# A change to a kernel

A Trainium2 kernel in Tile. Each change is traced through the code before it is run; then its result is given, and at the end why.

## The inputs

From the reference program:

~~~python
D_MODEL = 2048
BATCH = 1
SEQ = 512
DEPTH = 1
CHUNK = 64
N_META = 16
HEAD_DIM = 128
D_ATTN = D_MODEL // 2
ATTN_HEADS = D_ATTN // HEAD_DIM
POOL_WINDOWS = (2, 4, 8, 16)
N_POOL_GROUPS = len(POOL_WINDOWS)
D_POOL = D_MODEL // 2
POOL_GROUP_DIM = D_POOL // N_POOL_GROUPS
D_FF = 11 * D_MODEL // 4
CONV_WIDTH = 3
Q_BLOCK = 128
EPS = 1e-6
SPLIT_SIZES = (D_ATTN, D_ATTN, D_ATTN, ATTN_HEADS, D_POOL, D_MODEL, D_MODEL)
SPLIT_IDX = tuple(int(i) for i in np.cumsum(SPLIT_SIZES)[:-1])
D_IN = sum(SPLIT_SIZES)
F_OFF = 3 * D_ATTN
kernel_name = 'hybrid_fox_pool_convffn'
_drawn_inputs = setup_inputs
def setup_inputs(seed: int = 0) -> dict:
    key = jax.random.key(seed)
    ks = jax.random.split(key, 18)
    f32 = jnp.float32
    nrm = lambda k, shape, s: jax.random.normal(k, shape, f32) * s
    gain = lambda k, n: jnp.ones((DEPTH, n), f32) + nrm(k, (DEPTH, n), 0.02)
    b_in = nrm(ks[4], (DEPTH, D_IN), 0.02)
    f_bias = jax.random.uniform(ks[5], (DEPTH, ATTN_HEADS), f32, 1.0, 5.0)
    b_in = b_in.at[:, F_OFF:F_OFF + ATTN_HEADS].add(f_bias)
    return {
        'x': nrm(ks[0], (BATCH, SEQ, D_MODEL), 1.0),
        'meta_tokens': nrm(ks[1], (N_META, D_MODEL), 1.0),
        'mix_pre_g': gain(ks[2], D_MODEL),
        'w_in': nrm(ks[3], (DEPTH, D_MODEL, D_IN), D_MODEL ** -0.5),
        'b_in': b_in,
        'w_attn_o': nrm(ks[6], (DEPTH, D_ATTN, D_MODEL), D_ATTN ** -0.5),
        'pool_w': nrm(ks[7], (DEPTH, N_POOL_GROUPS, POOL_GROUP_DIM, POOL_GROUP_DIM), POOL_GROUP_DIM ** -0.5),
        'pool_scale': jnp.ones((DEPTH, D_POOL), f32) + nrm(ks[8], (DEPTH, D_POOL), 0.1),
        'w_pool_o': nrm(ks[9], (DEPTH, D_POOL, D_MODEL), D_POOL ** -0.5),
        'w_out': nrm(ks[10], (DEPTH, D_MODEL, D_MODEL), D_MODEL ** -0.5),
        'mix_post_g': gain(ks[11], D_MODEL),
        'ffn_pre_g': gain(ks[12], D_MODEL),
        'w_ffn_up': nrm(ks[13], (DEPTH, D_MODEL, 2 * D_FF), D_MODEL ** -0.5),
        'ffn_conv_w': nrm(ks[14], (DEPTH, CONV_WIDTH, 2 * D_FF), CONV_WIDTH ** -0.5),
        'ffn_conv_b': nrm(ks[15], (DEPTH, 2 * D_FF), 0.02),
        'w_ffn_down': nrm(ks[16], (DEPTH, D_FF, D_MODEL), D_FF ** -0.5),
        'ffn_post_g': gain(ks[17], D_MODEL),
    }
def setup_inputs(seed=0):
    import zlib
    import numpy as np
    out = dict(_drawn_inputs(seed))
    spreads = {}
    factors = {'mix_pre_g': 2.981,
     'mix_post_g': 3.519,
     'ffn_pre_g': 3.493,
     'ffn_conv_b': 3.475,
     'ffn_post_g': 4.884}
    for name, (base, spread) in spreads.items():
        noise = np.random.default_rng([zlib.crc32(name.encode()), seed]).standard_normal(out[name].shape)
        drawn = base * np.exp(spread * noise) if base else spread * noise
        out[name] = __import__('jax').numpy.asarray(drawn.astype(out[name].dtype))
    for name, factor in factors.items():
        out[name] = (out[name] * factor).astype(out[name].dtype)
    return out
~~~

## The kernel

This version passes the check below.

~~~python
from contextlib import ExitStack
import concourse.bass as bass
import concourse.tile as tile
from concourse import mybir
from concourse._compat import with_exitstack
F32 = mybir.dt.float32
F32R = mybir.dt.float32r
AF = mybir.ActivationFunctionType
OP = mybir.AluOpType
AX = mybir.AxisListType
PSUM = bass.MemoryType.PSUM
DRAM = bass.MemoryType.DRAM
RAW, HI, LO = 6, 4, 4
LOOK = 3
NOUT = 6
P = 128
D = 2048
KT = D // P
META = 16
SEQ = 512
L = META + SEQ
T0 = META - 2
NT = L - T0
NA = 258
NB = 256
HB = T0 + NA
H2 = L - NA
XN = L // 2
HK = KT // 2
H = 8
DFF = 5632
FT = DFF // P
GRP = 4
NG = FT // GRP
EPS = 1e-6
NF = 64
NEG = -1e30
SCALE = P ** -0.5
C_BIN = 0
C_G = [64, 80, 96, 112]
C_W = 128
C_B = C_W + 3 * 88
C_PS = C_B + 88
C_BF = C_PS + 8
C_N = C_BF + 1
def f32(ap):
    return ap.bitcast(F32)
@with_exitstack
def block(ctx, tc, xT, win, wf, wao, wpw, wpo, wout, wup, wdn, consts, out):
    nc = tc.nc
    ctx.enter_context(tc.manual_schedule())
    act, dve, pool, pe = nc.scalar, nc.vector, nc.gpsimd, nc.tensor
    cp = ctx.enter_context(tc.tile_pool(name="const", bufs=1))
    fp = ctx.enter_context(tc.tile_pool(name="act", bufs=NF))
    wp = ctx.enter_context(tc.tile_pool(name="wts", bufs=2))
    sp = ctx.enter_context(tc.tile_pool(name="small", bufs=4))
    psum = ctx.enter_context(ExitStack())
    dp = ctx.enter_context(tc.tile_pool(name="dram", bufs=1, space=DRAM))
    def F(name, dt=F32, n=L):
        return fp.tile([P, n], dt, name=name, tag="F")
    banks = []
    def psum_banks(name, single):
        psum.close()
        banks[:] = psum.enter_context(tc.tile_pool(name=name, bufs=8, space=PSUM)), single
    def mm_ps(name):
        return banks[0].tile([P, 1024], F32, name=name, tag="mm", bufs=3)
    def s_ps(name):
        return banks[0].tile([P, 512], F32, name=name, tag="s", bufs=banks[1])
    psum_banks("psum", 8)
    cs = cp.tile([P, C_N], F32, name="cs")
    def col(i, n=1):
        return cs[:, i:i + n]
    order = []
    NC = 4
    qkv = [t for h in range(H) for t in (h, 8 + h, 16 + h)]
    xpairs = list(zip(qkv[NC::2], qkv[NC + 1::2]))
    gates = [(32 + i, 33 + i) for i in range(0, 32, 2)]
    for i in range(4):
        xpairs += [(24 + 2 * i, 25 + 2 * i)] + gates[4 * i:4 * i + 4]
    order += [("in", m) for m in qkv[:NC]]
    order += [("pair", ("in", a), ("in", b)) for a, b in xpairs]
    order += [("pw",)] + [("po", j) for j in range(8)] + [("ao", j) for j in range(8)]
    out_steps = [(i, (0, 1)) for i in range(2, NOUT)] + [(i, (0,)) for i in (0, 1)]
    out_steps += [(i, (0,)) for i in range(NOUT, KT)] + [(i, (1,)) for i in (0, 1, *range(NOUT, KT))]
    order += [("out", i) for i, _ in out_steps]
    NH = 6
    KE, KX = 5, 5
    ups = lambda f0, f1: [("up", s * FT + f) for f in range(f0, f1) for s in (0, 1)]
    order += ups(0, NH) * 2
    order += [("pair", ("up", f), ("up", FT + f)) for f in range(NH, FT)]
    order += [("dn", g, m) for g in range(NG) for m in range(4)]
    srcs = {
        "in": lambda m: win[m], "ao": lambda c: wao[c], "pw": lambda: wpw, "po": lambda c: wpo[c],
        "out": lambda m: wout[m], "up": lambda m: wup[m], "dn": lambda g, m: wdn[g, m],
    }
    loads, units, base = [], [], []
    for key in order:
        base.append(len(units))
        if key[0] == "pair":
            at0 = len(loads)
            for src in key[1:]:
                loads += [(srcs[src[0]](src[1]), c) for c in (0, 1024)]
            units += [(i, at0) for i in ("11", "12", "S2", "S1", "S3", "S4", "22")]
        else:
            for c in (0, 1024):
                units.append(("", len(loads)))
                loads.append((srcs[key[0]](*key[1:]), c))
    raws, sources, ready, sums = {}, {}, {}, {}
    at = {"load": 0, "sum": 0, "hi": 0, "lo": 0, "use": 0, "live": 0}
    NU = len(units)
    NL = len(loads)
    def load_next():
        n = at["load"]
        if n < NL:
            src, c = loads[n]
            raw = wp.tile([P, 1024], F32, name="wraw", tag="wraw", bufs=RAW)
            nc.sync.dma_start(raw, src[:, c:c + 1024])
            raws[n] = raw
            at["load"] += 1
            at["live"] += 1
    def raw_of(n):
        while at["load"] <= n:
            load_next()
        return raws.get(n)
    def drop(n):
        del raws[n]
        at["live"] -= 1
    def load_ahead():
        while at["load"] < NL and at["live"] < RAW:
            load_next()
    def make_source():
        i = at["sum"]
        kind, n = units[i]
        if kind == "":
            sources[i] = raw_of(n)
        else:
            a11, a12, a21, a22 = (raw_of(n + j) for j in range(4))
            if kind == "S2":
                for name in ("S1", "S2"):
                    sums[name] = wp.tile([P, 1024], F32, name="wsum", tag="wsum", bufs=2)
                dve.tensor_tensor(sums["S1"], a21, a22, op=OP.add)
                dve.tensor_tensor(sums["S2"], sums["S1"], a11, op=OP.subtract)
            elif kind == "S3":
                dve.tensor_tensor(a21, a11, a21, op=OP.subtract)
                drop(n)
            elif kind == "S4":
                dve.tensor_tensor(a12, a12, sums["S2"], op=OP.subtract)
            sources[i] = {"11": a11, "12": a12, "S3": a21, "S4": a12, "22": a22}.get(kind) or sums[kind]
        at["sum"] += 1
    def make_hi():
        i = at["hi"]
        while at["sum"] <= i:
            make_source()
        ready[i] = [wp.tile([P, 1024], F32R, name="whi", tag="whi", bufs=HI)]
        act.copy(ready[i][0], sources[i])
        at["hi"] += 1
    def make_lo():
        i = at["lo"]
        while at["hi"] <= i:
            make_hi()
        lo = wp.tile([P, 1024], F32R, name="wlo", tag="wlo", bufs=LO)
        dve.tensor_tensor(lo, sources.pop(i), f32(ready[i][0]), op=OP.subtract)
        ready[i].append(lo)
        kind, n = units[i]
        last = {"": 0, "S3": 2, "S4": 1, "22": 3}.get(kind)
        if last is not None:
            drop(n + last)
        at["lo"] += 1
    def prepare(n, ahead=1, ahead2=None):
        n = min(n, NU - 8)
        while at["lo"] < n:
            make_lo()
            for step, d, make in (("sum", 2 * ahead if ahead2 is None else ahead2, make_source), ("hi", ahead, make_hi)):
                if at[step] < min(at["lo"] + d, NU - 8):
                    make()
    def weights(*key, ahead=1):
        n = at["use"]
        assert order[n] == key, (order[n], key)
        at["use"] += 1
        u = base[n]
        prepare(u + (LOOK if ahead else 1), ahead)
        if ahead:
            load_ahead()
        def w(t):
            if t >= 8 and ahead:
                prepare(u + 1 + LOOK)
                load_ahead()
            c = P * (t % 8)
            hi, lo = ready[u + t // 8]
            return hi[:, c:c + P], lo[:, c:c + P]
        return w
    def pair_weights(*key):
        n = at["use"]
        assert order[n] == ("pair", *key), (order[n], key)
        at["use"] += 1
        u = base[n]
        def unit(i):
            prepare(u + i + 1 + LOOK, 0, 1)
            load_ahead()
            hi, lo = ready[u + i]
            return lambda k: (hi[:, P * k:P * (k + 1)], lo[:, P * k:P * (k + 1)])
        return unit
    def last_weights(i):
        at["quarter"] = at.get("quarter", 2 * NL - 16)
        while at["quarter"] < min(2 * NL, 2 * NL - 16 + i + 5):
            q = at["quarter"]
            raw = raw_of(q // 2)[:, 512 * (q % 2):512 * (q % 2 + 1)]
            hi, lo = F("dh", F32R, 512), F("dl", F32R, 512)
            split(raw, hi, lo)
            last_w.append((hi, lo))
            at["quarter"] += 1
            if q % 2:
                drop(q // 2)
            load_ahead()
        return last_w[i]
    last_w = []
    class Side:
        def __init__(self):
            self.gens, self.wait = [], 0.0
        def add(self, gen):
            self.gens.append(gen)
        def tick(self, us):
            if self.gens:
                self.wait -= us
            while self.gens and self.wait <= 0:
                try:
                    self.wait += next(self.gens[0])
                except StopIteration:
                    self.gens.pop(0)
        def finish(self):
            while self.gens:
                self.wait = 0.0
                self.tick(0.0)
    side, side2 = Side(), Side()
    def split(src, hi, lo):
        act.copy(hi, src)
        dve.tensor_tensor(lo, src, f32(hi), op=OP.subtract)
    def mm3(parts, nk, w, x, more=False):
        us = sum(3 * (xs.stop - xs.start) / 2330.0 for _, xs in parts)
        for k in range(nk):
            wh, wl = w(k)
            xh, xl = x(k)
            for j, (a, b) in enumerate(((wh, xh), (wh, xl), (wl, xh))):
                for po, xs in parts:
                    pe.matmul(po, a, b[:, xs], start=k == 0 and j == 0 and not more,
                              stop=k == nk - 1 and j == 2, skip_group_check=more)
            side.tick(us)
            side2.tick(us)
    ones = cp.tile([P, P], F32, name="ones")
    pool.memset(ones, 1.0)
    ident = cp.tile([P, P], F32, name="ident")
    pool.affine_select(ident, ones, [[1, P]], OP.is_equal, 0.0, base=0, channel_multiplier=-1)
    def rstd_from(accs, dst, n):
        a, s = F("rs_a", n=n), F("rs_s", n=n)
        m = n // 2 if n > 512 else n
        for c in (slice(i, i + m) for i in range(0, n, m)):
            ps = s_ps("ps_rs")[:, :m]
            for j, t in enumerate(accs):
                pe.matmul(ps, ones, t[:, c], start=j == 0, stop=j == len(accs) - 1)
            dve.tensor_scalar(a[:, c], ps, 1.0 / D, EPS, op0=OP.mult, op1=OP.add)
        act.activation(s, a, AF.Sqrt)
        dve.reciprocal(dst, s)
        dve.tensor_tensor(s, a, dst, op=OP.mult)
        dve.scalar_tensor_tensor(s, s, -0.5, dst, op0=OP.mult, op1=OP.mult)
        dve.scalar_tensor_tensor(dst, s, 1.5, dst, op0=OP.add, op1=OP.mult)
    FULL = [(slice(248, 512), slice(0, 264)), (slice(512, 776), slice(264, 528))]
    TAIL = [(slice(254, 512), slice(T0, HB)), (slice(512, 768), slice(HB, L))]
    wfr = cp.tile([P, KT * H + KT], F32, name="wfr")
    xr = [F("xr") for _ in range(KT)]
    nc.sync.dma_start(wfr, wf)
    for k in range(KT):
        nc.sync.dma_start(xr[k], xT[k])
        if k in (1, 7, 13, 15):
            load_next()
        if k == 2:
            nc.sync.dma_start(cs, consts)
    warm = sp.tile([P, 1], F32, name="warm", bufs=1)
    dve.memset(warm, 0.0)
    act.activation(warm, warm, AF.Identity)
    wf_s2 = [wp.tile([P, 8, P], F32R, name="wf_s", tag="wlo", bufs=LO) for _ in range(2)]
    wfr3 = wfr[:, :KT * H].rearrange("p (k m) -> p k m", m=H)
    dve.memset(f32(wf_s2[0]), 0.0)
    pool.memset(f32(wf_s2[1]), 0.0)
    def split_f(t):
        src = wfr3[:, 8 * t:8 * t + 8]
        act.copy(wf_s2[t][:, :, 0:H], src)
        dve.tensor_tensor(wf_s2[t][:, :, 32:32 + H], src, f32(wf_s2[t][:, :, 0:H]), op=OP.subtract)
    xb = {}
    def split_x(k, g):
        for parts in (((0, 0, XN), (1, XN, L)) if k < HK else ((2, 0, L),)):
            e, c0, c1 = parts
            if e < 2:
                t = F("xb", F32R)
                hi, lo = t[:, :XN], t[:, XN:]
                xb[e, k] = hi, lo
            else:
                hi, lo = F("xh", F32R), F("xl", F32R)
                for n in range(2):
                    c = slice(XN * n, XN * (n + 1))
                    xb[n, k] = hi[:, c], lo[:, c]
            act.activation(hi, xr[k][:, c0:c1], AF.Identity, scale=g)
            dve.scalar_tensor_tensor(lo, xr[k][:, c0:c1], g, f32(hi), op0=OP.mult, op1=OP.subtract)
    def x_step(pss, w, k):
        for j, (a, b) in enumerate(((0, 0), (0, 1), (1, 0))):
            for e in range(2):
                pe.matmul(pss[e], w[a], xb[e, k][b], start=k == 0 and j == 0, stop=k == KT - 1 and j == 2)
    xacc = [F("acc"), F("acc")]
    sq = {}
    def square_sum(k):
        if k >= 2:
            (pool if k % 2 else dve).tensor_tensor(xacc[k % 2], xacc[k % 2], sq.pop(k), op=OP.add)
    pf, pq = ([s_ps(n)[:, :XN] for _ in range(2)] for n in ("pf", "pq"))
    w_f = lambda k: wf_s2[k // 8][:, k % 8]
    w_q = None
    for k in range(KT):
        g = wfr[:, KT * H + k:KT * H + k + 1]
        if k == 0:
            split_f(0)
        split_x(k, g)
        if k == 1:
            w_q = weights("in", 0, ahead=0)
            split_f(1)
        if k < 2:
            act.activation(xacc[k], xr[k], AF.Square)
        else:
            sq[k] = F("sq")
            if k % 2:
                pool.tensor_tensor(sq[k], xr[k], xr[k], op=OP.mult)
            else:
                act.activation(sq[k], xr[k], AF.Square)
        if k >= 3:
            square_sum(k - 3)
        for j in range(2):
            for e in range(2):
                pe.matmul(pf[e], w_f(k), xb[e, k][j], start=k == 0 and j == 0, stop=k == KT - 1 and j == 1)
        for kk in ((), (0, 1))[k == 1] if k < 2 else (k,):
            x_step(pq, w_q(kk), kk)
        if k == 7:
            make_lo()
    for k in range(KT - 3, KT):
        square_sum(k)
    rstd = cp.tile([P, L], F32, name="rstd")
    c_dram = dp.tile([H, L], F32, name="c_dram")
    ccol = cp.tile([P, 4, H], F32, name="ccol")
    ccol2 = cp.tile([2, H], F32, name="ccol2")
    cmeta = cp.tile([2, H, META], F32, name="cmeta")
    def norm_x():
        dve.tensor_tensor(xacc[0], xacc[0], xacc[1], op=OP.add)
        yield 8.0
        rstd_from(xacc[:1], rstd, L)
    def forget():
        fx, fa = (wp.tile([P, 1024], F32, name=n, tag="wsum", bufs=2)[:H, :L] for n in ("fx", "fa"))
        fb, fc = (F(n)[:H] for n in ("fb", "fc"))
        for e in range(2):
            c = slice(XN * e, XN * (e + 1))
            act.copy(fa[:, c], pf[e][32:32 + H])
            dve.tensor_tensor(fx[:, c], fa[:, c], pf[e][:H], op=OP.add)
        dve.tensor_tensor(fx, fx, rstd[:H], op=OP.mult)
        act.activation(fx, fx, AF.Identity, bias=cs[:H, C_BF:C_BF + 1])
        act.activation(fa, fx, AF.Abs)
        yield 1.0
        act.activation(fa, fa, AF.Exp, scale=-1.0)
        dve.tensor_scalar(fb, fa, 1.0, None, op0=OP.add)
        act.activation(fc, fb, AF.Ln)
        yield 1.0
        dve.tensor_scalar(fb, fb, -1.0, None, op0=OP.add)
        dve.tensor_tensor(fa, fa, fb, op=OP.subtract)
        dve.tensor_tensor(fc, fc, fa, op=OP.add)
        dve.scalar_tensor_tensor(fx, fx, 0.0, fc, op0=OP.min, op1=OP.subtract)
        yield 1.0
        cur, nxt = fx, fa
        sh = 1
        while sh < L:
            dve.tensor_copy(nxt[:, :sh], cur[:, :sh])
            dve.tensor_tensor(nxt[:, sh:], cur[:, sh:], cur[:, :L - sh], op=OP.add)
            cur, nxt = nxt, (fb if nxt is fa else fa)
            sh *= 2
            yield 1.0
        nc.gpsimd.dma_start(c_dram, cur)
        nc.gpsimd.dma_start(cmeta, c_dram[:, :META].unsqueeze(0).to_broadcast([2, H, META]))
        yield 1.0
    def forget_columns():
        cur = F("fc")[:H]
        nc.gpsimd.dma_start(cur, c_dram)
        pc = s_ps("pc")
        for i in range(4):
            pe.transpose(pc[:, 8 * i:8 * i + 8], cur[:, META + P * i:META + P * (i + 1)], ident[:H, :H])
        dve.tensor_copy(ccol, pc[:, :32].rearrange("p (i h) -> p i h", h=H))
        pc2 = s_ps("pc2")
        pe.transpose(pc2[:2, :H], cur[:, T0:META], ident[:H, :H])
        dve.tensor_copy(ccol2, pc2[:2, :H])
    def strassen(keys, blocks, n, skip=0, late=None):
        unit = pair_weights(*keys)
        a, b, c = (s_ps(x)[:, :n] for x in ("pua", "pub", "puc"))
        zg, zv = F("z"), F("z")
        def product(i, ps, block, more=False):
            mm3([(ps, slice(0, n))], HK, unit(i), blocks[block], more)
        gl, gr, vl, vr = zg[:, :n], zg[:, n:2 * n - skip], zv[:, :n], zv[:, n:2 * n - skip]
        p5 = sp.tile([P, XN], F32, name="snap", tag="snap", bufs=1)[:, :n]
        product(0, a, "11")
        act.copy(gl, a)
        product(1, b, "21")
        if late:
            side.add(late)
        product(2, a, "T2", True)
        act.copy(gr, a[:, skip:])
        dve.tensor_tensor(gl, gl, b, op=OP.add)
        product(3, c, "T1")
        act.copy(p5, c)
        product(4, a, "T3", True)
        act.copy(vr, a[:, skip:])
        product(5, c, "22", True)
        dve.tensor_tensor(vr, vr, p5[:, skip:], op=OP.add)
        product(6, a, "T4", True)
        act.copy(vl, a)
        dve.tensor_tensor(gr, gr, c[:, skip:], op=OP.add)
        return zg, zv
    xts = {}
    qkv_dram = dp.tile([24, P, L], F32, name="qkv_dram")
    sig_dram = dp.tile([32, P, L], F32, name="sig_dram")
    d_dram = dp.tile([8, P, L], F32, name="d_dram")
    def sums_of_x(ks):
        for k in ks:
            for i in (k, HK + k):
                act.activation(xr[i], xr[i], AF.Identity, scale=wfr[:, KT * H + i:KT * H + i + 1])
            yield 2.0
            (b11, b12), (b21, b22) = ((xr[i][:, :XN], xr[i][:, XN:]) for i in (k, HK + k))
            dve.tensor_tensor(b11, b12, b11, op=OP.subtract)
            dve.tensor_tensor(b12, b22, b12, op=OP.subtract)
            h13, h24 = F("h13", F32R), F("h24", F32R)
            act.copy(h13, xr[k])
            dve.tensor_tensor(b22, b22, b11, op=OP.subtract)
            dve.tensor_tensor(b21, b21, b22, op=OP.subtract)
            act.copy(h24, xr[HK + k])
            yield 2.0
            for names, h, t in ((("T1", "T3"), h13, xr[k]), (("T4", "T2"), h24, xr[HK + k])):
                lo = F("lt", F32R)
                dve.tensor_tensor(lo, t, f32(h), op=OP.subtract)
                for j, name in enumerate(names):
                    c = slice(XN * j, XN * (j + 1))
                    xts[name, k] = h[:, c], lo[:, c]
            yield 2.0
    def pools(j, u):
        win_ = 2 << (j // 2)
        a, sh, v = u, 1, 0
        while sh < win_:
            b = F("us")
            if win_ < 16:
                v += sh
                dve.tensor_tensor(b[:, v:], a[:, v:], a[:, v - sh:L - sh], op=OP.add)
            else:
                dve.tensor_copy(b[:, :sh], a[:, :sh])
                dve.tensor_tensor(b[:, sh:], a[:, sh:], a[:, :L - sh], op=OP.add)
            a, sh = b, sh * 2
            yield 2.5
        d = F("d")
        dve.scalar_tensor_tensor(d[:, T0:], a[:, T0:], 1.0 / win_, u[:, T0:], op0=OP.mult, op1=OP.subtract)
        if win_ == 16:
            dve.scalar_tensor_tensor(d[:, T0:T0 + 1], a[:, T0:T0 + 1], 1.0 / (T0 + 1), u[:, T0:T0 + 1],
                                     op0=OP.mult, op1=OP.subtract)
        nc.gpsimd.dma_start(d_dram[j][:, T0:], d[:, T0:])
        yield 2.0
    def x_out(m, z):
        yield 1.0
        if m not in qkv[:NC]:
            dve.tensor_tensor(z, z, rstd, op=OP.mult)
            yield 2.0
        act.activation(z, z, AF.Identity if m < 32 else AF.Sigmoid, bias=col(C_BIN + m))
        if 24 <= m < 32:
            side2.add(pools(m - 24, z))
        else:
            nc.gpsimd.dma_start(qkv_dram[m] if m < 24 else sig_dram[m - 32], z)
            yield 2.0
    def x_evac(m, pss):
        z = F("z")
        for e in range(2):
            c = slice(XN * e, XN * (e + 1))
            dve.tensor_tensor(z[:, c], pss[e], rstd[:, c], op=OP.mult)
        side.add(x_out(m, z))
    def d_loads():
        for j in range(8):
            t = F("d")
            nc.sync.dma_start(t[:, T0:], d_dram[j][:, T0:])
            ds.append(t)
        yield 0.1
    ds = []
    XBLOCKS = {"11": lambda k: xb[0, k], "21": lambda k: xb[0, HK + k], "22": lambda k: xb[1, HK + k]}
    XBLOCKS.update({n: lambda k, n=n: xts[n, k] for n in ("T1", "T2", "T3", "T4")})
    side.add(norm_x())
    side2.add(sums_of_x(range(KX)))
    for m in qkv[1:NC]:
        w = weights("in", m)
        pss = [s_ps("pk")[:, :XN] for _ in range(2)]
        for k in range(KT):
            x_step(pss, w(k), k)
            for lane in (side, side2):
                lane.tick(6 * XN / 2330.0)
        if m == qkv[1]:
            side.finish()
            x_evac(qkv[0], pq)
            side.add(forget())
        x_evac(m, pss)
    side2.finish()
    side2.add(sums_of_x(range(KX, HK)))
    side2.finish()
    for ma, mb in xpairs:
        last = (ma, mb) == xpairs[-1]
        za, zb = strassen((("in", ma), ("in", mb)), XBLOCKS, XN, late=d_loads() if last else None)
        side.add(x_out(ma, za))
        side.add(x_out(mb, zb))
    side.finish()
    side2.finish()
    psum_banks("psum2", 2)
    vmeta = cp.tile([P, H, META], F32, name="vmeta")
    ah, al = [None] * H, [None] * H
    s2 = cp.tile([2, H, META], F32, name="s2")
    def crow_load(h):
        crow = F("crow")
        nc.gpsimd.dma_start(crow, c_dram[h:h + 1, :].to_broadcast([P, L]))
        return crow
    def normalise(s, st, nk):
        dve.reciprocal(st[:, 3:4], st[:, 2:3])
        dve.tensor_scalar(s[:, :nk], s[:, :nk], st[:, 3:4], None, op0=OP.mult)
    def attention(h):
        raw = []
        for i in range(3):
            raw.append(F("qkv"))
            nc.sync.dma_start(raw[i], qkv_dram[8 * i + h])
        crow = crow_load(h)
        yield 3.0
        (qh, ql), (kh, kl) = parts = [(F(n + "h", F32R), F(n + "l", F32R)) for n in "qk"]
        for t, hl in zip(raw, parts):
            split(t, *hl)
        vT = raw[2]
        dve.tensor_copy(vmeta[:, h, :], vT[:, :META])
        ah[h], al[h] = F("ah", F32R), F("al", F32R)
        vh, vl = F("vh", F32R, SEQ), F("vl", F32R, SEQ)
        vmh = sp.tile([META, P], F32R, name="vmh", bufs=2)
        vml = sp.tile([META, P], F32R, name="vml", bufs=2)
        pv = s_ps("pv")
        for j in range(4):
            pe.transpose(pv[:, P * j:P * (j + 1)], vT[:, META + P * j:META + P * (j + 1)], ident)
        split(pv, vh, vl)
        pvm = s_ps("pvm")
        pe.transpose(pvm[:META, :P], vT[:, :META], ident)
        split(pvm[:META, :P], vmh, vml)
        yield 2.0
        p2 = s_ps("p2")
        for j, (a, b) in enumerate(((qh, kh), (qh, kl), (ql, kh))):
            pe.matmul(p2[:, :256], a[:, T0:T0 + P], b[:, :256], start=j == 0, stop=j == 2)
        dve.tensor_copy(s2[:, h, :], p2[:2, :META])
        yield 1.5
        probs = [None] * 4
        for i in (3, 2, 1, 0):
            q0 = META + P * i
            nk = q0 + P
            dd = F("dd")
            act.activation(dd[:, :nk], crow[:, :nk], AF.Identity, scale=-1.0, bias=ccol[:, i, h:h + 1])
            pool.affine_select(dd[:, q0:nk], dd[:, q0:nk], [[-1, P]], OP.is_ge, NEG, base=0, channel_multiplier=1)
            if i < 3:
                ps = s_ps("ps")
                parts = [(ps[:, :max(nk, 256)], slice(0, max(nk, 256)))]
                pss = ps[:, :nk]
            else:
                ps = mm_ps("ps3")
                parts = [(ps[:, po], xs) for po, xs in FULL]
                pss = ps[:, 248:776]
            for j, (a, b) in enumerate(((qh, kh), (qh, kl), (ql, kh))):
                for po, xs in parts:
                    pe.matmul(po, a[:, q0:nk], b[:, xs], start=j == 0, stop=j == 2)
            s = F("s")
            dve.scalar_tensor_tensor(s[:, :nk], pss, SCALE, dd[:, :nk], op0=OP.mult, op1=OP.add)
            st = sp.tile([P, 4], F32, name="st", bufs=6)
            dve.reduce_max(st[:, 0:1], s[:, :nk], axis=AX.X)
            dve.tensor_scalar(st[:, 1:2], st[:, 0:1], -1.0, None, op0=OP.mult)
            act.activation(s[:, :nk], s[:, :nk], AF.Exp, bias=st[:, 1:2], accum_out=st[:, 2:3])
            probs[i] = (s, st, nk)
            yield 2.6
            if i < 3:
                normalise(*probs[i + 1])
        normalise(*probs[0])
        yield 2.5
        pth, ptl = [None] * 4, [None] * 4
        for j in (3, 2, 1, 0):
            pt = (s_ps if j % 2 else mm_ps)("pt")
            for i in range(j, 4):
                pe.transpose(pt[:, P * i:P * (i + 1)], probs[i][0][:, META + P * j:META + P * (j + 1)], ident)
            hi, lo = F("pth", F32R, SEQ), F("ptl", F32R, SEQ)
            if j == 3:
                pool.memset(f32(hi[:, 256:384]), 0.0)
                pool.memset(f32(lo[:, 256:384]), 0.0)
            split(pt[:, P * j:512], hi[:, P * j:], lo[:, P * j:])
            pth[j], ptl[j] = hi, lo
            yield 1.4
        pm = s_ps("pm")
        for i in range(4):
            pe.transpose(pm[:META, P * i:P * (i + 1)], probs[i][0][:, :META], ident)
        mh, ml = F("pth", F32R, SEQ), F("ptl", F32R, SEQ)
        split(pm[:META], mh[:META], ml[:META])
        yield 3.0
        pa = s_ps("pa")
        steps = [(vmh, vml, mh[:META], ml[:META], 0)]
        for j in range(4):
            c = slice(P * j, P * (j + 1))
            steps.append((vh[:, c], vl[:, c], pth[j], ptl[j], min(P * j, 256)))
        for n, (a, b, c, d, q0) in enumerate(steps):
            for j, (u, w) in enumerate(((a, c), (a, d), (b, c))):
                pe.matmul(pa[:, q0:], u, w[:, q0:], start=n == 0 and j == 0, stop=n == 4 and j == 2)
        split(pa, ah[h][:, META:], al[h][:, META:])
        yield 0
    def meta_queries():
        d2 = cp.tile([2, H, META], F32, name="d2")
        dve.tensor_tensor(d2, ccol2.unsqueeze(2).to_broadcast([2, H, META]), cmeta, op=OP.subtract)
        dve.scalar_tensor_tensor(s2, s2, SCALE, d2, op0=OP.mult, op1=OP.add)
        pool.affine_select(s2, s2, [[0, H], [-1, META]], OP.is_ge, NEG, base=T0, channel_multiplier=1)
        m2 = cp.tile([2, H], F32, name="m2")
        z2 = cp.tile([2, H], F32, name="z2")
        dve.reduce_max(m2, s2, axis=AX.X)
        dve.tensor_tensor(s2, s2, m2.unsqueeze(2).to_broadcast([2, H, META]), op=OP.subtract)
        act.activation(s2, s2, AF.Exp)
        dve.reduce_sum(z2, s2, axis=AX.X)
        dve.reciprocal(z2, z2)
        dve.tensor_tensor(s2, s2, z2.unsqueeze(2).to_broadcast([2, H, META]), op=OP.mult)
        mask = cp.tile([P, H, 2], F32, name="mask")
        m1 = cp.tile([P, H, 2], F32, name="m1")
        on = ones[:, :16].rearrange("p (h q) -> p h q", q=2)
        pool.affine_select(m1, on, [[-META, H], [0, 2]], OP.is_ge, 0.0, base=0, channel_multiplier=1)
        pool.affine_select(mask, m1, [[META, H], [0, 2]], OP.is_ge, 0.0, base=META - 1, channel_multiplier=-1)
        yield 4.0
        pt = s_ps("pt2")
        pe.transpose(pt[:, :2], s2.rearrange("q h k -> q (h k)"), ident[:2, :2])
        bd = cp.tile([P, H, 2], F32, name="bd")
        dve.tensor_tensor(bd, pt[:, :2].unsqueeze(1).to_broadcast([P, H, 2]), mask, op=OP.mult)
        vm = cp.tile([P, P], F32, name="vm")
        pvm = s_ps("pvm2")
        pe.transpose(pvm[:, :P], vmeta.rearrange("p h k -> p (h k)"), ident)
        dve.tensor_copy(vm, pvm[:, :P])
        yield 4.0
        pa = s_ps("pa2")
        pe.matmul(pa[:, :16], vm, bd.rearrange("p h q -> p (h q)"), start=True, stop=True)
        for h in range(H):
            split(pa[:, 2 * h:2 * h + 2], ah[h][:, T0:META], al[h][:, T0:META])
        yield 0
    def half_proj(name, w, i, xs_h, xs_l):
        ps = mm_ps(name)
        mm3([(ps[:, po], xs) for po, xs in TAIL], 8, lambda k: w(8 * (i % 2) + k), lambda k: (xs_h[k], xs_l[k]))
        return ps[:, 254:768]
    yh, yl = [], []
    dh, dl = {}, {}
    def pool_out(g, w):
        for a in range(2):
            ps = mm_ps("py")
            mm3([(ps[:, po], xs) for po, xs in TAIL], 2, lambda k: w(4 * g + 2 * a + k),
                lambda k: (dh[2 * g + k], dl[2 * g + k]))
            s = col(C_PS + 2 * g + a)
            hi, lo = F("yh", F32R), F("yl", F32R)
            act.activation(hi[:, T0:], ps[:, 254:768], AF.Identity, scale=s)
            dve.scalar_tensor_tensor(lo[:, T0:], ps[:, 254:768], s, f32(hi[:, T0:]), op0=OP.mult, op1=OP.subtract)
            yh.append(hi)
            yl.append(lo)
    for j, t in enumerate(ds):
        dh[j], dl[j] = F("dh", F32R), F("dl", F32R)
        split(t[:, T0:], dh[j][:, T0:], dl[j][:, T0:])
    ds.clear()
    def lane(n):
        yield 12.0 * n
        for h in range(n, H, 2):
            yield from attention(h)
        if n:
            yield from meta_queries()
    w = weights("pw")
    for g in range(4):
        pool_out(g, w)
        if g == 0:
            forget_columns()
    side.add(lane(0))
    side2.add(lane(1))
    po_dram = dp.tile([KT, P, L], F32, name="po_dram")
    sg = {}
    def gate_load(n):
        if n < 32:
            sg[n] = F("sg")
            nc.sync.dma_start(sg[n], sig_dram[n])
    gate_load(16)
    gate_load(17)
    for j in range(KT):
        if j % 2 == 0:
            w = weights("po", j // 2)
        ps = half_proj("ppo", w, j, yh, yl)
        gate_load(18 + j)
        t = sg.pop(16 + j)
        dve.tensor_tensor(t[:, T0:], t[:, T0:], ps, op=OP.mult)
        nc.gpsimd.dma_start(po_dram[j][:, T0:], t[:, T0:])
    side.finish()
    side2.finish()
    mh, ml = [], []
    pl = {}
    def sum_load(j):
        if j < KT:
            gate_load(j)
            pl[j] = F("pl")
            nc.sync.dma_start(pl[j][:, T0:], po_dram[j][:, T0:])
    sum_load(0)
    sum_load(1)
    for j in range(KT):
        if j % 2 == 0:
            w = weights("ao", j // 2)
        sum_load(j + 2)
        ps = half_proj("pao", w, j, ah, al)
        m, p = sg.pop(j), pl.pop(j)
        dve.tensor_tensor(m[:, T0:], m[:, T0:], ps, op=OP.mult)
        dve.tensor_tensor(m[:, T0:], m[:, T0:], p[:, T0:], op=OP.add)
        mh.append(F("mh", F32R))
        ml.append(F("ml", F32R))
        split(m[:, T0:], mh[j][:, T0:], ml[j][:, T0:])
    HALF = [(0, NA, T0), (H2 - T0, NA, H2)]
    r_dram = dp.tile([KT, P, SEQ], F32, name="r_dram")
    h_dram = dp.tile([2, KT, P, NA], F32, name="h_dram")
    act_dram = dp.tile([FT, P, SEQ], F32, name="act_dram")
    z_dram = dp.tile([2 * NH, P, NA], F32, name="z_dram")
    hb = [[], []]
    mix = [[None] * KT for _ in range(2)]
    macc = [None, None]
    def mixer_out(i, es):
        w = weights("out", i)
        if len(es) == 2:
            big = mm_ps("pw2")
            pss = [big[:, :NA], big[:, 512:512 + NA]]
        else:
            pss = [s_ps("pw")[:, :NA]]
        mm3([(ps, slice(HALF[e][2], HALF[e][2] + NA)) for e, ps in zip(es, pss)], KT, w,
            lambda k: (mh[k], ml[k]))
        for e, ps in zip(es, pss):
            if mix[e][i] is None:
                both = F("mix", n=2 * NA)
                mix[e][i & ~1], mix[e][i | 1] = both[:, :NA], both[:, NA:]
            act.activation(mix[e][i], ps, AF.Identity, scale=col(C_G[1] + i))
            sq = F("sq2", n=NA)
            act.activation(sq, ps, AF.Square)
            if macc[e] is None:
                macc[e] = sq
            else:
                dve.tensor_tensor(macc[e], macc[e], sq, op=OP.add)
    def mixer_norm(e, mix, acc, pace, pace2):
        o, n, c = HALF[e]
        yield 4.0
        rs1, rs2, acc2 = F("rs1", n=NA), F("rs2", n=NA), F("acc3", n=NA)
        xs = [None] * (KT + 3)
        def x_load(i):
            if i < KT:
                xs[i] = F("x2", n=NA)
                nc.sync.dma_start(xs[i], xT[i][:, c:c + n])
        for i in range(3):
            x_load(i)
        rstd_from([acc], rs1, n)
        sqs = [None] * KT
        skip = 2 * e or META - T0
        for i in range(KT + 2):
            yield pace
            if i < KT:
                t = mix[i]
                dve.tensor_tensor(t, t, rs1, op=OP.mult)
            if i > 2:
                (dve if i % 2 else pool).tensor_tensor(acc2, acc2, sqs[i - 2], op=OP.add)
            if i < KT:
                pool.tensor_tensor(t, t, xs[i], op=OP.add)
                xs[i] = None
                x_load(i + 3)
                nc.sync.dma_start(r_dram[i][:, c + skip - META:c + n - META], t[:, skip:])
            if 1 <= i <= KT:
                sqs[i - 1] = F("sq3", n=NA) if i > 1 else acc2
                act.activation(sqs[i - 1], mix[i - 1], AF.Square)
        yield 2.0
        rstd_from([acc2], rs2, n)
        for i in range(KT + 2):
            yield pace2
            if i > 1:
                hl = hb[e][i - 2]
                dve.tensor_tensor(hl[:, NA:], mix[i - 2], f32(hl[:, :NA]), op=OP.subtract)
            if i < KT:
                t = mix[i]
                dve.scalar_tensor_tensor(t, t, col(C_G[2] + i), rs2, op0=OP.mult, op1=OP.mult)
            if 1 <= i <= KT:
                hl = F("h2", F32R, 2 * NA)
                act.copy(hl[:, :NA], mix[i - 1])
                nc.sync.dma_start(h_dram[e, i - 1], mix[i - 1])
                hb[e].append(hl)
    for n, (i, es) in enumerate(out_steps):
        mixer_out(i, es)
        if n == KT - 1:
            side.finish()
            side.add(mixer_norm(0, mix[0], macc[0], 1.7, 1.5))
    side.finish()
    side.add(mixer_norm(1, mix[1], macc[1], 1.7, 1.5))
    psum_banks("psum3", 8)
    ts = {}
    def sums_of_h(ks):
        for k in ks:
            t13, t24 = F("t13", n=2 * NA), F("t24", n=2 * NA)
            for t, parts in ((t13, ((0, k), (1, k))), (t24, ((1, HK + k), (0, HK + k)))):
                for j, (e, i) in enumerate(parts):
                    nc.sync.dma_start(t[:, NA * j:NA * (j + 1)], h_dram[e, i])
            yield 3.0
            b11, b12, b22, b21 = t13[:, :NA], t13[:, NA:], t24[:, :NA], t24[:, NA:]
            dve.tensor_tensor(b11, b12, b11, op=OP.subtract)
            dve.tensor_tensor(b12, b22, b12, op=OP.subtract)
            h13, h24 = F("h13", F32R, 2 * NA), F("h24", F32R, 2 * NA)
            act.copy(h13, t13)
            dve.tensor_tensor(b22, b22, b11, op=OP.subtract)
            dve.tensor_tensor(b21, b21, b22, op=OP.subtract)
            act.copy(h24, t24)
            yield 2.0
            for names, h, t in ((("T1", "T3"), h13, t13), (("T2", "T4"), h24, t24)):
                lo = F("lt", F32R, 2 * NA)
                dve.tensor_tensor(lo, t, f32(h), op=OP.subtract)
                for j, name in enumerate(names):
                    ts[name, k] = h[:, NA * j:NA * (j + 1)], lo[:, NA * j:NA * (j + 1)]
            yield 1.5
    def h_block(e, k):
        hl = hb[e][k]
        return hl[:, :NA], hl[:, NA:]
    BLOCKS = {
        "11": lambda k: h_block(0, k), "21": lambda k: h_block(0, HK + k), "22": lambda k: h_block(1, HK + k),
        "T1": lambda k: ts["T1", k], "T2": lambda k: ts["T2", k],
        "T3": lambda k: ts["T3", k], "T4": lambda k: ts["T4", k],
    }
    yacc = [None] * KT
    def combine(zg, zv, f):
        v, g = F("cv", n=SEQ), F("cv", n=SEQ)
        ms = ((zg, g, f), (zv, v, FT + f))
        for z, a, m in ms:
            act.activation(a, z[:, 2:NT], AF.Identity, scale=col(C_W + 2 * 88 + m), bias=col(C_B + m))
        yield 2.2
        for z, a, m in ms:
            dve.scalar_tensor_tensor(a, z[:, 1:NT - 1], col(C_W + 88 + m), a, op0=OP.mult, op1=OP.add)
            dve.scalar_tensor_tensor(a, z[:, 0:SEQ], col(C_W + m), a, op0=OP.mult, op1=OP.add)
            yield 2.8
        act.activation(g, g, AF.Gelu_apprx_tanh)
        yield 2.8
        dve.tensor_tensor(g, g, v, op=OP.mult)
        nc.gpsimd.dma_start(act_dram[f], g)
        yield 0.1
    def up_half(e, n, m):
        w = weights("up", m)
        ps = s_ps("pu0")[:, :NA]
        z = F("z") if e else F("z0", n=NA)
        if e:
            nc.sync.dma_start(z[:, :NA], z_dram[n])
        mm3([(ps, slice(0, NA))], KT, w, lambda k: h_block(e, k))
        if e:
            act.copy(z[:, NA:NT], ps[:, 2:])
        else:
            act.copy(z, ps)
            nc.gpsimd.dma_start(z_dram[n], z)
        return z
    for e in range(2):
        if e == 1:
            side.finish()
            side2.add(sums_of_h(range(KE)))
        for f in range(NH):
            zg, zv = (up_half(e, 2 * f + j, j * FT + f) for j in (0, 1))
            if e == 1:
                side.add(combine(zg, zv, f))
    side2.finish()
    side2.add(sums_of_h(range(KE, HK)))
    side2.finish()
    acts = [[] for _ in range(NG)]
    def act_group(g):
        ys = []
        for f in range(GRP * g, GRP * (g + 1)):
            y = F("y", n=SEQ)
            nc.sync.dma_start(y, act_dram[f])
            ys.append(y)
        yield 3.0
        for y in ys:
            hi, lo = F("fh", F32R, SEQ), F("fl", F32R, SEQ)
            split(y, hi, lo)
            acts[g].append((hi, lo))
            yield 2.0
    for f in range(NH, FT):
        zg, zv = strassen((("up", f), ("up", FT + f)), BLOCKS, NA, 2, act_group(0) if f == FT - 1 else None)
        side.add(combine(zg, zv, f))
    def down(g, m4, xs, c0, n, sink):
        w = weights("dn", g, m4)
        for a in range(4):
            ps = s_ps("pd")
            mm3([(ps[:, :n], slice(c0, c0 + n))], GRP, lambda k: w(4 * a + k), lambda k: xs[k])
            sink(4 * m4 + a, ps[:, :n])
    def accumulate(i, ps):
        if yacc[i] is None:
            yacc[i] = F("yacc", n=SEQ)
            act.copy(yacc[i], ps)
        else:
            dve.tensor_tensor(yacc[i], yacc[i], ps, op=OP.add)
    for g in range(NG - 1):
        side.finish()
        side.add(act_group(g + 1))
        assert len(acts[g]) == GRP
        for m4 in range(4):
            down(g, m4, acts[g], 0, SEQ, accumulate)
        acts[g] = None
    side.finish()
    def final(c0, accs):
        rr = []
        def r_load(n):
            while len(rr) < min(n, KT // 2):
                i = 2 * len(rr)
                rr.append(F("rr", n=SEQ))
                nc.sync.dma_start(rr[-1].rearrange("p (a n) -> p a n", a=2),
                                  r_dram[i:i + 2, :, c0:c0 + 256].rearrange("a p n -> p a n"))
        r_load(KT // 2 if c0 else 4)
        yield 4.0
        rs3 = F("rs3", n=256)
        rstd_from(accs, rs3, 256)
        ys = [yacc[i][:, c0:c0 + 256] for i in range(KT)]
        def scale(eng, i):
            if c0:
                eng.tensor_tensor(ys[i], ys[i], rs3, op=OP.mult)
            else:
                dve.scalar_tensor_tensor(ys[i], ys[i], col(C_G[3] + i), rs3, op0=OP.mult, op1=OP.mult)
        def add_out(eng, i):
            eng.tensor_tensor(ys[i], ys[i], rr[i // 2][:, 256 * (i % 2):256 * (i % 2) + 256], op=OP.add)
            nc.sync.dma_start(out[i][:, c0:c0 + 256], ys[i])
        for i in range(0, KT - 1, 3):
            for f in (scale, add_out):
                for j, eng in enumerate((dve, dve, pool) if c0 else (dve, pool, pool)):
                    f(eng, i + j)
            r_load(i // 2 + 5)
            yield 2.2
        for f in (scale, add_out):
            f(dve, KT - 1)
    act.activation(warm, warm, AF.Sqrt)
    wl_ = [None] * KT
    for e in range(2):
        c0 = 256 * e
        acc = F("acc4", n=256)
        accs, todo = [acc], []
        def square(i, y):
            sq = F("sq4", n=256) if i else acc
            act.activation(sq, y, AF.Square)
            if e:
                act.activation(y, y, AF.Identity, scale=col(C_G[3] + i))
            if i >= KT - 3:
                accs.append(sq)
            elif i:
                (dve if i % 2 else pool).tensor_tensor(acc, acc, sq, op=OP.add)
        for i in range(KT):
            if e == 0:
                wl_[i] = last_weights(i)
            wh, wl = wl_[i]
            ps = s_ps("pd")
            mm3([(ps[:, :256], slice(c0, c0 + 256))], GRP,
                lambda k: (wh[:, P * k:P * (k + 1)], wl[:, P * k:P * (k + 1)]), lambda k: acts[NG - 1][k])
            y = yacc[i][:, c0:c0 + 256]
            dve.tensor_tensor(y, y, ps[:, :256], op=OP.add)
            todo.append((i, y))
            if i >= 2:
                square(*todo.pop(0))
        for t in todo:
            square(*t)
        side.add(final(c0, accs))
    side.finish()
_ORDER = ["xT", "win", "wf", "wao", "wpw", "wpo", "wout", "wup", "wdn", "consts"]
def _arrange(inputs):
    import numpy as np
    a = {k: np.asarray(v) for k, v in inputs.items()}
    r = np.concatenate([a["meta_tokens"], a["x"][0]], axis=0)
    w_in, b_in = a["w_in"][0], a["b_in"][0]
    cols = np.r_[0:3072, 3080:8200]
    def stationary(w):
        k, m = w.shape
        return w.reshape(k // P, P, m // P, P).transpose(2, 1, 0, 3)
    def pairs(w):
        s = stationary(w)
        return s.reshape(s.shape[0] // 2, 2, P, s.shape[2], P).transpose(0, 2, 1, 3, 4)
    def vec(v):
        return v.reshape(-1, P).T
    wd = a["w_ffn_down"][0].reshape(NG, GRP, P, 4, 4, P).transpose(0, 3, 2, 4, 1, 5)
    bf = np.zeros((P, 1), b_in.dtype)
    bf[:H, 0] = b_in[3072:3080]
    consts = np.concatenate(
        [vec(b_in[cols])] + [vec(a[n]) for n in ("mix_pre_g", "mix_post_g", "ffn_pre_g", "ffn_post_g")]
        + [vec(a["ffn_conv_w"][0][j]) for j in range(3)] + [vec(a["ffn_conv_b"][0]), vec(a["pool_scale"][0]), bf],
        axis=1)
    pw = np.stack([stationary(a["pool_w"][0][g]).transpose(1, 0, 2, 3) for g in range(4)])
    res = {
        "xT": r.T.reshape(KT, P, L),
        "win": stationary(w_in[:, cols]).reshape(64, P, 2048),
        "wf": np.concatenate([w_in[:, 3072:3080].reshape(KT, P, H).transpose(1, 0, 2).reshape(P, KT * H),
                              vec(a["mix_pre_g"][0])], axis=1),
        "wao": pairs(a["w_attn_o"][0]).reshape(8, P, 2048),
        "wpw": pw.transpose(1, 0, 2, 3, 4).reshape(P, 2048),
        "wpo": pairs(a["w_pool_o"][0]).reshape(8, P, 2048),
        "wout": stationary(a["w_out"][0]).reshape(KT, P, 2048),
        "wup": stationary(a["w_ffn_up"][0]).reshape(2 * FT, P, 2048),
        "wdn": wd.reshape(NG, 4, P, 2048),
        "consts": consts,
    }
    return {k: np.ascontiguousarray(v) for k, v in res.items()}
def kernel(**inputs):
    import numpy as np
    import concourse.bacc as bacc
    from concourse.bass_utils import run_bass_kernel_spmd
    arrays = _arrange(inputs)
    nc = bacc.Bacc("TRN2", target_bir_lowering=False, num_devices=1)
    args = [nc.dram_tensor(n, arrays[n].shape, F32, kind="ExternalInput").ap() for n in _ORDER]
    out = nc.dram_tensor("out", (KT, P, SEQ), F32, kind="ExternalOutput").ap()
    with tile.TileContext(nc) as tc:
        block(tc, *args, out)
    r = run_bass_kernel_spmd(nc, [arrays], core_ids=[0])
    got = r.results[0]["out"]
    return np.ascontiguousarray(got.transpose(2, 0, 1).reshape(1, SEQ, D))
~~~

## The check

Each version is built for the chip and then run in the instruction-level simulator with its race detector on. The run must end, and the outputs must be finite and agree with the reference within bounds. A version can fail by a data race, a semaphore race, a deadlock, NaN or inf, wrong values, a read of memory that it has not written, or a refusal by the build. The simulator fills memory that was never written with NaN and refuses most reads of bytes that still belong to an earlier tile. Tile gives a tile its slot at its first write; tiles of one tag take their slots in the order in which the code first writes them, while other ready work may be reordered; a deadlock over slots is found when the kernel is built.

## Change 1, to the kernel above

~~~diff
--- before.py
+++ after.py
@@ -452,7 +452,7 @@
                 dve.tensor_copy(b[:, :sh], a[:, :sh])
                 dve.tensor_tensor(b[:, sh:], a[:, sh:], a[:, :L - sh], op=OP.add)
             a, sh = b, sh * 2
-            yield 2.5
+            yield 1.5
         d = F("d")
         dve.scalar_tensor_tensor(d[:, T0:], a[:, T0:], 1.0 / win_, u[:, T0:], op0=OP.mult, op1=OP.subtract)
         if win_ == 16:
@@ -460,23 +460,26 @@
                                      op0=OP.mult, op1=OP.subtract)
         nc.gpsimd.dma_start(d_dram[j][:, T0:], d[:, T0:])
         yield 2.0
-    def x_out(m, z):
+    def x_out(*mz, scaled=False):
         yield 1.0
-        if m not in qkv[:NC]:
-            dve.tensor_tensor(z, z, rstd, op=OP.mult)
-            yield 2.0
-        act.activation(z, z, AF.Identity if m < 32 else AF.Sigmoid, bias=col(C_BIN + m))
-        if 24 <= m < 32:
-            side2.add(pools(m - 24, z))
-        else:
-            nc.gpsimd.dma_start(qkv_dram[m] if m < 24 else sig_dram[m - 32], z)
+        if not scaled:
+            for m, z in mz:
+                dve.tensor_tensor(z, z, rstd, op=OP.mult)
+                yield 1.5
+            yield 3.0 if 24 <= mz[0][0] < 32 else 6.0
+        for m, z in mz:
+            act.activation(z, z, AF.Identity if m < 32 else AF.Sigmoid, bias=col(C_BIN + m))
+            if 24 <= m < 32:
+                side2.add(pools(m - 24, z))
+            else:
+                nc.gpsimd.dma_start(qkv_dram[m] if m < 24 else sig_dram[m - 32], z)
             yield 2.0
     def x_evac(m, pss):
         z = F("z")
         for e in range(2):
             c = slice(XN * e, XN * (e + 1))
             dve.tensor_tensor(z[:, c], pss[e], rstd[:, c], op=OP.mult)
-        side.add(x_out(m, z))
+        side.add(x_out((m, z), scaled=True))
     def d_loads():
         for j in range(8):
             t = F("d")
@@ -497,8 +500,8 @@
                 lane.tick(6 * XN / 2330.0)
         if m == qkv[1]:
             side.finish()
+            side.add(forget())
             x_evac(qkv[0], pq)
-            side.add(forget())
         x_evac(m, pss)
     side2.finish()
     side2.add(sums_of_x(range(KX, HK)))
@@ -506,8 +509,7 @@
     for ma, mb in xpairs:
         last = (ma, mb) == xpairs[-1]
         za, zb = strassen((("in", ma), ("in", mb)), XBLOCKS, XN, late=d_loads() if last else None)
-        side.add(x_out(ma, za))
-        side.add(x_out(mb, zb))
+        side.add(x_out((ma, za), (mb, zb)))
     side.finish()
     side2.finish()
     psum_banks("psum2", 2)
~~~

### Trace

1. The hunks in order.
- `pools`: `yield 2.5` becomes `yield 1.5`; only the spacing on `side2` changes. Tag F tiles `us` and `d`, and `d_dram`.
- `x_out`: takes several (m, z) pairs and a `scaled` flag; the scaling of both tiles precedes both activations, with a pause of 3.0 or 6.0. Touches z in tag F, `rstd`, `qkv_dram`, `sig_dram`.
- `x_evac`: passes `(m, z), scaled=True`.
- First loop: `side.add(forget())` moves ahead of `x_evac(qkv[0], pq)`. Touches `pf`, `fx`/`fa` in tag wsum (2 slots), `fb`/`fc` in F.
- `xpairs` loop: one `x_out` with both tiles instead of two.

2. Is each tile scaled exactly once? Before, `m not in qkv[:NC]` decided. `x_evac` is called for qkv[0] to qkv[3] only, has multiplied by `rstd[:, c]` and passes `scaled=True`. The pairs start at `qkv[NC::2]`, then 24 to 63, so no m of the first four is among them; they take the default False and both z are multiplied. The arithmetic is the same.

3. Does the new loop treat each m correctly? The for body holds the activation, the branch and, at the same depth as the branch, `yield 2.0`. The pool pairs are (24,25), (26,27), (28,29), (30,31), so the members of a pair belong to one class and `mz[0][0]` describes both. `yield 3.0 if ... else 6.0` yields the whole conditional. m and z are locals of the generator, bound from its arguments, so no late binding can mix tiles.

4. Is `rstd` written before `forget` reads it? `side.finish()` runs first and drains `norm_x`, whose `rstd_from(xacc[:1], rstd, L)` writes it. `x_evac` also follows the finish. `forget` is a generator, and adding it emits nothing; its first part runs at the first tick of qkv[2]. The reads of `pq` in `x_evac` stay where they were.

5. PSUM in the first phase: `pf` 2, `pq` 2, `pk` 2, `ps_rs` 2 make 8 slots. The `pk` of qkv[2] needs two more, and its first matmul is emitted before the first tick. If its slots came from `pf`, PE would wait for ACT and DVE reads inside `forget`. Those reads depend on matmuls already issued and on `rstd`, not on the new `pk`. Moving `forget` to the front puts fewer instructions before those reads. No cycle there.

6. Could tag wsum lock up? S1 and S2 need the two slots that `fx` and `fa` hold, and S1 is written on DVE, the engine of the scan. If S1 were emitted before the last use of `fa`, DVE would wait on its own later instruction.
- Units: 0 to 7 belong to the four single tiles; 8 is "11", 9 "12", 10 "S2".
- After qkv[0], `lo` = 2 and `sum` = 2. qkv[1] runs `prepare(5)`: the first `make_lo` lifts `sum` to 3, then one make per trip, so `sum` = `lo` + 1. `prepare(6)`, (7), (8), (9) leave `sum` at 7, 8, 9, 10. Unit 10 is made at `prepare(10)`, in qkv[3] at k = 8.
- Ticks between `side.add(forget())` and that point: 16 of qkv[2] plus 8 of qkv[3] = 24, each 6*264/2330 = 0.68, in all 16.3.
- The scan has 10 trips (1 to 512). The first writes `fa`, the second `fb`, the tenth reads `fa` and writes `fb`. Pauses before the tenth: 3 + 9 = 12.0, about 19 ticks with the first.
Before, x_out of qkv[0] put 3.0 more in front, about 23 ticks. The margin widens from one tick to about five.

7. The same move keeps z of qkv[0] alive through `forget`. Does tag F, 64 slots, overflow? Held: `xb` 16 + 16 = 32 and `xr` 16, base 48. Each k of `sums_of_x` adds four tiles and frees two `xr`, at 6.0 per k, counted from the start of qkv[1].
- Near 22 (k = 3): 48 + 6, then h13, h24 and the first `lt` make 57; z0, z1, z2 and `fb` make 61. `fc` ended in the third stage of `forget`.
- Near 26 (k = 4): 56 + h13, h24 = 58, with z0, z1, z2 makes 61; `fb` is gone near 24.6.
- Near 28: 59 at the `lt` write, z1 and z2, so 61, or 62 if z0 lingers.
All stay below 64. After qkv[3] the eight `xb[1, k]` of k < 8 are free, so the last three k go from 50 to 56 with z2 and z3 beside them.

8. F in the pair phase: the eight "11" tiles, 16 for "21"/"22" and 32 for the T blocks make 56, so 8 remain. A pair lasts 56 mm3 steps of 3*264/2330 = 0.34, about 19.0. `x_out` now lasts 1 + 1.5 + 1.5 + 6 + 2 + 2 = 14 for gates, 11 for pool pairs, so the previous z tiles are through `x_out` before the next pair ends; no backlog grows.
- First trip: leftover x_out of qkv[2] and qkv[3] take about 4 of 19, beside zg and zv.
- Middle, (30,31), window 16: activation of the first z at 7, `pools` from then, 4 * 1.5 + 2 = 8 each. Live: both u, two `us` tiles, zg (from 8.2) and zv (from 13.6): 6, so 62. At `d`: a, d, two u, zg, zv, again 6. The second pool runs into the next pair with u, a, b and the two z: 5; the new zg comes only at 8.2 there.
- The shorter pool pause ends these tiles sooner.

9. Last trip: `late` adds `d_loads` behind the previous x_out, so it is emitted near 14 of the last pair, or in the products after. By then "11" is released and T1/T3 finished at about 13.6, so eight `d` tiles fit easily. Are all `d_dram` rows written in the code before? The pools of m = 30, 31 begin four pairs earlier and need 16 on `side2`; they are emitted long before. The last x_out is drained by `side.finish()` ahead of `psum_banks("psum2", 2)`, so `qkv_dram` and `sig_dram` are complete before attention and gates load them.

10. Operand legality: no new operand kind. `dve.tensor_tensor(z, z, rstd)` is SBUF with all 128 partitions, one start quadrant, which the Trainium skill's rule on two Vector inputs in different quadrants leaves out of trouble. Each z is fully written by the last `act.copy(vl, a)` and `tensor_tensor(gr, ...)` before its x_out is added.

11. Weighing: the riskiest points are tag wsum against the scan and tag F with z of qkv[0] held longer. The first closes with `while at["lo"] < n` reaching unit 10 only after 24 ticks against 19; the second with counts of at most 62 of 64. The remaining doubt is the exact release accounting of tag F. The forecast is a pass.

Verdict before the run: it passes the check (chance of passing: 90 in 100).

### Result

The version passed the check.

## Why change 1 passed

A near version deadlocked:

~~~text
DeadlockException: Deadlock detected!
Tile wraw_982 (needed by I-983, InstDMACopy from kernel.py::117) is waiting for a slot of tag 'wraw' (without tag= or offset=, a tile's tag is its name) of pool 'wts' (bufs=6); all of that tag's slots are held by wraw_461, wraw_463, wraw_465, wraw_536, wraw_623, wraw_693.
Tile wsum_857 (needed by I-859, InstTensorTensor from kernel.py::142) is waiting for a slot of tag 'wsum' (without tag= or offset=, a tile's tag is its name) of pool 'wts' (bufs=2); all of that tag's slots are held by fa_736, wsum_856.
If the tiles on a line above must be live at the same time, raise bufs= for their tag or give some of them another tag.
[cut]
~~~

From that version to this one:

~~~diff
--- before.py
+++ after.py
@@ -467,5 +467,5 @@
                 dve.tensor_tensor(z, z, rstd, op=OP.mult)
                 yield 1.5
-        yield 3.0 if 24 <= mz[0][0] < 32 else 6.0
+            yield 3.0 if 24 <= mz[0][0] < 32 else 6.0
         for m, z in mz:
             act.activation(z, z, AF.Identity if m < 32 else AF.Sigmoid, bias=col(C_BIN + m))
@@ -501,6 +501,6 @@
         if m == qkv[1]:
             side.finish()
+            side.add(forget())
             x_evac(qkv[0], pq)
-            side.add(forget())
         x_evac(m, pss)
     side2.finish()
~~~

The fragile point is tag `wsum`: two slots, held first by `fx` and `fa` of `forget`, then by S1 and S2 of the first pair. Code order decides it. The scan's tenth trip is the last reader of `fa` and must be emitted before S2's first write.

`make_source` emits S1 and S2 at `prepare(10)`, in qkv[3] at k = 8, after 24 ticks of 6*264/2330 = 0.68. With `side.add(forget())` in front of `x_evac(qkv[0], pq)`, the pauses ahead of trip ten sum to 3 + 9 = 12, so it is emitted at tick 18.

The near version queued x_out of qkv[0] first, and its `yield 3.0 if ... else 6.0` ran for scaled tiles too: 1 + 6 + 2 = 9, total 21, tick 31. S2 came first. The message matches: `wsum_857`, needed by I-859, waits while `fa_736` and `wsum_856` hold the tag. S1 had taken `fx`'s slot, free after trip one. The `wraw` line is likely a consequence.

By count, indenting the yield alone gives 15 and tick 22 (`norm_x` ends at tick 12 of qkv[1] and leaves `side.wait` at 8 - 12*0.68 = -0.16), and moving `forget` alone gives tick 18; neither was run by itself. The passing kernel had that 15, a margin of two ticks.

On a chip. No chip run of this version is shown, and a pass in the simulator leaves that open.

The trace in hindsight. The forecast was right, and step 6 decided it: `fa` in tag `wsum` against the unit-10 sums, which is where the near version deadlocked.

Step 6, "If S1 were emitted before the last use of `fa`, DVE would wait": S1 takes the slot of `fx`; S2 waits. Steps 6 and 11, "about 19 ticks" and "24 ticks against 19": 12/0.68 rounds up to 18, a margin of six rather than "about five". Step 6, "about 23 ticks" and "from one tick": with the -0.16 left by `norm_x` the count is 22, a margin of two. Step 4, "drains `norm_x`": it had already ended at tick 12 of qkv[1], so `side.finish()` found nothing left; `rstd` is written before `forget` all the same.

Step 8, "zg (from 8.2)" and "the new zg comes only at 8.2": `act.copy(gl, a)` follows product 0, so 8*0.34 = 2.7. The middle count of 6 already included zg, so its 62 stands; the 5 in the next pair becomes 6, also 62. Step 9, "begin four pairs earlier": the pair (30,31) is four pairs before the last, but its pools begin in the pair after it, three before; the conclusion holds.

The build's pass settles step 11's doubt about tag F releases.

To carry over. When a change alters yields or the order of generators that hold slots of a shared tag, sum the pauses ahead of the last use of each held tile and compare them with the ticks before the next tile of that tag is first written.
